# A change to a kernel

A Trainium2 kernel in raw Bass. Each change is traced through the code before it is run; then its result is given, and at the end why.

## The inputs

From the reference program:

~~~python
D_MODEL = 1024
BATCH = 1
SEQ = 512
DEPTH = 1
GRID_W = 64
CTX_LEN = 256
D_MIX = D_MODEL
RET_HEADS = 4
RET_WIDTH = D_MIX // 2
RET_DK = RET_WIDTH // RET_HEADS
RET_DV = RET_WIDTH // RET_HEADS
GLA_HEADS = 4
GLA_WIDTH = D_MIX - RET_WIDTH
GLA_DV = GLA_WIDTH // GLA_HEADS
GLA_DK = GLA_DV // 2
GLA_RANK = 16
GLA_GATE_NORM = 16.0
CHUNK = 64
ROPE_BASE = 10000.0
N_KEYS = 128
N_EXPERTS = N_KEYS * N_KEYS
PEER_HEADS = 8
PEER_TOPK = 16
PEER_DQ = 256
PEER_BLOCK = 128
N_MOD = 6
EPS = 1e-6
IN_SIZES = (RET_WIDTH, RET_WIDTH, RET_WIDTH, RET_WIDTH,
            GLA_HEADS * GLA_DK, GLA_HEADS * GLA_DK, GLA_WIDTH, GLA_WIDTH,
            GLA_RANK, GLA_RANK)
IN_COLS = sum(IN_SIZES)
F32 = jnp.float32
PLE_DIM = 256
D_MIX_2 = D_MODEL
CONV_WIDTH = D_MIX_2 // 2
CONV_HEADS = 8
POOL_WIDTH = D_MIX_2 - CONV_WIDTH
POOL_WINDOWS = (2, 4, 8, 16)
POOL_GROUP = POOL_WIDTH // len(POOL_WINDOWS)
IN_PROJ_WIDTH = 3 * CONV_WIDTH + POOL_WIDTH
CONV_K = 3
PEER_QDIM = 256
def setup_inputs(seed=0):
    out = dict(first_inputs(seed))
    for name, value in second_inputs(seed + 1).items():
        if name != "x":
            out[name + "_2"] = value
    return out
def setup_inputs(seed=0):
    import zlib
    import numpy as np
    out = dict(_drawn_inputs(seed))
    spreads = {}
    factors = {'norm1_w': 2.829,
     'gla_gk_bias_f': 3.721,
     'gla_gk_bias_b': 3.542,
     'g_ple_2': 7.811,
     'norm2_w': 2.708}
    for name, (base, spread) in spreads.items():
        noise = np.random.default_rng([zlib.crc32(name.encode()), seed]).standard_normal(out[name].shape)
        drawn = base * np.exp(spread * noise) if base else spread * noise
        out[name] = __import__('jax').numpy.asarray(drawn.astype(out[name].dtype))
    for name, factor in factors.items():
        out[name] = (out[name] * factor).astype(out[name].dtype)
    return out
~~~

## The kernel

This version passes the check below. Parts that the changes do not touch are left out, as marked.

~~~python
import numpy as np
from contextlib import ExitStack
import concourse.bass as bass
from concourse import mybir
P = 128
F32 = mybir.dt.float32
U32 = mybir.dt.uint32
ALU = mybir.AluOpType
ACT = mybir.ActivationFunctionType
AX_X = mybir.AxisListType.X
D = 1024
KT = D // P
L = 512
TT = L // P
LC = 256
TC = LC // P
HEADS = 4
DV = 128
RET_DK = 128
GLA_DK = 64
PAIRS = 2
RANK = 16
GATE_NORM = 16.0
EPS = 1e-6
GRID_W = 64
CW = 512
RING = 3
FWD, BWD = 0, 1
PH = 8
TOPK = 16
# ... lines 31 to 38 stand in the diff
TILE_ROWS = PH * TOPK
QUADS = P // 32
ALL_HEADS = 2 * N_HEADS
ALL_ROWS = 2 * N_ROWS
ALL_TILES = 2 * TT
N_PAIRS = ALL_ROWS // 2
TILE_PAIRS = TILE_ROWS // 2
WINDOWS = (2, 4, 8, 16)
PAD = 8
LOWEST = -3.0e38
EARLY = L - P - PAD
LATE = L - EARLY
WIDE = 384 + L + 256
C_IDENT, C_E32 = 0, 128
N_FIRST = 160
C_COS, C_SIN = N_FIRST, N_FIRST + L
C_AHEAD = C_SIN + L
C_BEHIND = C_AHEAD + WIDE
C_TRI = C_BEHIND + 384 + L
TRI_PREFIX, TRI_SUFFIX, TRI_AFTER, TRI_BEFORE, TRI_ONES = range(5)
C_TWICE = C_TRI + 5 * 128
C_IOTA = C_TWICE + 192
C_GRP = C_IOTA + 16
N_CONST = C_GRP + 4
VEC = [("c", 8), ("c_ctx", 8), ("b_mod", 48), ("norm1_w", 8), ("norm2_w", 8), ("g_mix_2", 8),
       ("g_ffn_2", 8), ("g_ple_2", 8), ("conv_w_2", 12), ("pool_scale_2", 4)]
VEC_AT = {}
for _name, _rows in VEC:
    VEC_AT[_name] = sum(r for n, r in VEC[:len(VEC_AT)])
N_VEC = sum(r for _, r in VEC)
W_RQ, W_RK, W_RV, W_RG, W_GQK, W_GV, W_GG, W_LR = 0, 512, 1024, 1536, 2048, 2560, 3072, 3584
CHUNKS = [(("w_mod", 0), 0), (("w_mod", CW), 1), (("w_mod", CW * 2), 2), (("w_mod", CW * 3), 3), (("w_in", W_RK), 0),
# ... lines 71 to 77 stand in the diff
CHUNK_LAST_JOB.update({("w_mod", CW * i): ("mod", i) for i in range(4)})
SUMMED_CHUNKS = (6, 7, 8, 9, 4, 5, 10, 11)
SUM_AREA = (0, 1, 2, 3, 0, 1, 0, 1)
SUM_JOB = {6: ("modT", 6), 7: ("modT", 7), 8: ("modT", 8), 9: ("modT", 9),
           4: ("g1", 0), 5: ("g1", 1), 10: ("g2", 0), 11: ("g2", 1)}
# ... lines 83 to 93 stand in the diff
    return sum(slot_of(k) == slot_of(i) for k in range(i + 1))
TIGHT = (32, 36)
def search_start(n):
    if n < N_HEADS:
        return 12 * n - 16
    early = {32: 490, 33: 500, 34: 514, 35: 528, 36: 552, 37: 564, 38: 578, 39: 592}
    return early[n] if n in early else 606 + 12 * (n - 40)
def part_dot(n, part):
    return search_start(n) + (2 * part // 3 if n in TIGHT else part)
EDGE_QUERIES = {23: 128, 54: 384}
def query_pair(n):
    if n in EDGE_QUERIES:
        return EDGE_QUERIES[n]
    return (search_start(n) - (4 if n in TIGHT else 8)) // 2
def score_pair(n):
    return query_pair(n) + (1 if n in TIGHT or n in EDGE_QUERIES else 2)
# ... lines 110 to 130 left out
def chunk_before(n):
    return max((m for m in range(n) if place_of(m) == place_of(n)), default=None)
# ... lines 133 to 144 left out
    m = np.arange(WIDE)[None, :]
    c[:, C_AHEAD:C_AHEAD + WIDE] = np.maximum(m - 384 - p, 0)
    c[:, C_BEHIND:C_BEHIND + 384 + L] = np.maximum(p + 384 - m, 0)[:, :384 + L]
    q = np.arange(P)[None, :]
    for i, tri in enumerate([p <= q, p >= q, p > q, p < q, p >= 0]):
        c[:, C_TRI + i * P:C_TRI + (i + 1) * P] = tri
    c[:, C_TWICE:C_TWICE + P] = 1 + np.eye(P)
    c[:, C_IOTA:C_IOTA + 16] = np.arange(16)
    c[:, C_E32:C_E32 + 32] = (p % 32 == np.arange(32)[None, :])
    c[:, C_GRP:C_GRP + 4] = (p // 32 == np.arange(4)[None, :])
    counts = np.zeros((4, L), np.float64)
    for g, w in enumerate(WINDOWS):
        counts[g] = np.clip(t + w // 2, 0, L) - np.clip(t - w // 2, 0, L)
    return c, (1.0 / counts).astype(np.float32)
STATS = ([("n1", t) for t in range(TT)]
         + [("nf", 0), ("nf", 1), ("gm", 0), ("gm", 1), ("nf", 2), ("gm", 2), ("gf", 0), ("nf", 3), ("gm", 3)]
# ... lines 161 to 169 stand in the diff
        self.bank, self.before, self.turn, self.last_in = [], [], 0, {}
    def add(self, name, who, bank=None):
        if bank is None:
            bank, self.turn = self.turn, (self.turn + 1) % 8
        self.bank.append(bank)
        self.before.append(self.last_in.get(bank))
        self.last_in[bank] = len(self.names)
        self.names.append(name)
        self.who.append(who)
        self.total[who] += 1
        self.rank.append(self.total[who])
    def number(self, *name):
        return self.names.index(name)
    def upto(self, n):
        return {w: sum(x == w for x in self.who[:n]) for w in "AD"}
def plan_jobs():
    jobs = PsumJobs()
    def tile(name, t, banks=(None, None), engines="AD"):
        for half, (who, bank) in enumerate(zip(engines, banks)):
            jobs.add(("nt", name, t, half), who, bank)
# ... lines 190 to 245 left out
            for s in range(TT - 1):
                jobs.add(("up", p, d, s), "D")
    for h in range(HEADS):
        for d in (FWD, BWD):
            jobs.add(("gs", h, d), "A")
    for c in range(TT):
        for odd in range(2):
            jobs.add(("go", c, odd), "A")
    jobs.add(("rg", 0), "D")
    for half in range(2):
        jobs.add(("yT", 0, half), "AD"[half])
    for n in range(2):
        jobs.add(("wo", 0, n), "D")
    tile("n1", 0, (0, 1))
    for t, bank in ((1, 6), (2, 7), (3, 5)):
        jobs.add(("rg", t), "D", bank)
# ... lines 262 to 273 stand in the diff
    for j in range(4):
        jobs.add(("cc", j), "A", 4 + 2 * (j % 2))
        jobs.add(("cv", j), "D", 5 + 2 * (j % 2))
    for g in range(4):
        jobs.add(("pu", g), "A", 4 + g)
    for j in range(4):
        jobs.add(("cb", j), "D", 4 + j)
    for g in range(4):
        jobs.add(("py", g), "A", 4 + g)
    for n in range(2):
        jobs.add(("wo2", 0, n), "D", 6 + n)
    tile("gf", 0, (6, 7))
    for n in range(2):
        jobs.add(("wo2", 1, n), "D", 6 + n)
    tile("gm", TT - 1, (6, 7))
    jobs.add(("ccL",), "A", 6)
# ... lines 290 to 295 left out
    tile("gf", 1, (6, 7), "AA")
# ... lines 297 to 299 left out
    for t in (2, 3):
        tile("gf", t, (6, 7), "AA")
# ... lines 302 to 321 left out
def build(nc, a, consts, inv_counts, out):
    jobs = plan_jobs()
    with ExitStack() as ctx:
# ... lines 325 to 400 left out
        rows = [at(ring, 2 * D * (k if k < 2 else k + 2), 2 * D) if k < 4 else at(scr, 2 * D * (k - 4), 2 * D)
                for k in range(SLOTS)]
# ... lines 403 to 478 left out
        row_in = [sem(f"row_in{i}") for i in range(SLOTS)]
        dotted, summed = sem("dotted"), sem("summed")
        xq_staged, xq_set, xq_last = sem("xq_staged"), sem("xq_set"), sem("xq_last")
# ... lines 482 to 490 left out
        def full(eng, *name):
            n = jobs.number(*name)
            eng.wait_ge(bank_ready, n + 1)
            return psum[jobs.bank[n]]
        def empty(eng, *name):
            n = jobs.number(*name)
            eng.wait_ge(emptied[jobs.who[n]], jobs.rank[n])
        def all_empty(eng, *last):
            for w, n in jobs.upto(jobs.number(*last) + 1).items():
                eng.wait_ge(emptied[w], n)
        def col_of(k):
            return (k % QUADS) * 4 + k // QUADS
        def chunk_read(eng, n):
            name, col = CHUNKS[n][0]
            if (name, col) in CHUNK_LAST_JOB:
                full(eng, *CHUNK_LAST_JOB[name, col])
            else:
                eng.wait_ge(mod_sum, SUMMED_CHUNKS.index(col // CW) + 1)
        def chunk_here(eng, n):
            eng.wait_ge(chunk_in[place_of(n)], 16 * loads_of(n))
            return chunk(n)
# ... lines 512 to 524 stand in the diff
            sp.dma_start(cols[:, :], a["cols"]).then_inc(vec_in, 16)
            sp.dma_start(const[:, 0:N_FIRST], consts[:, 0:N_FIRST]).then_inc(ident_in, 16)
            sp.dma_start(X[:, :, :], a["x"][0].rearrange("(t p) d -> p t d", p=P)).then_inc(x_in, 16)
            for c in range(4):
                load_chunk("w_mod", CW * c)
            load_chunk("w_in", W_RK)
            sp.dma_start(xc, a["ctx"][0].rearrange("(t p) d -> p t d", p=P)).then_inc(ctx_in, 16)
            sp.dma_start(lg[:, 0, 0:4], a["ret_decay_f"][0].partition_broadcast(P)).then_inc(lg_in, 16)
            sp.dma_start(lg[:, 0, 4:8], a["ret_decay_b"][0].partition_broadcast(P)).then_inc(lg_in, 16)
            load_chunk("w_mod", CW * 6)
            sp.dma_start(const[:, N_FIRST:], consts[:, N_FIRST:]).then_inc(const_in, 16)
            load_chunk("w_in", W_RQ)
            load_chunk("w_mod", CW * 7)
            load_chunk("w_in", W_RV)
            sp.dma_start(row_a[:, :], a["b_mod"][0, 2 * D:3 * D].partition_broadcast(P)).then_inc(row_a_in, 16)
            sp.wait_ge(gap_zeroed, 2)
            for d in (FWD, BWD):
                sp.dma_start(w_lr[:, :, 32 * d:32 * d + RANK],
                             a["w_in"][0].rearrange("(k p) n -> p k n", p=P)[:, :, W_LR + RANK * d:W_LR + RANK * (d + 1)]
# ... lines 544 to 549 left out
            for c in (8, 9, 4, 5, 10, 11):
                load_chunk("w_mod", CW * c)
            load_chunk("w_in", W_GQK)
            full(sp, "modT", 9)
            sp.dma_start(row_b[:, :], a["b_mod"][0, 5 * D:6 * D].partition_broadcast(P)).then_inc(row_b_in, 16)
            load_chunk("w_out", CW)
            load_chunk("w_in", W_GV)
            load_chunk("w_in", W_GG)
            load_chunk("w_in", W_RG)
            load_chunk("w_out", 0)
            w_q_rows = a["peer_w_q"][0].rearrange("(k p) n -> p k n", p=P)
            def load_block(i, w, part):
                sp.dma_start(block[i], w[:, :, part * CW:(part + 1) * CW]).then_inc(block_in[i], 16)
            full(sp, "go", TT - 1, 1)
            load_block(0, w_q_rows, 0)
            sp.dma_start(kT, a["peer_keys"]).then_inc(keys_in, 16)
            load_block(1, w_q_rows, 1)
# ... lines 567 to 575 stand in the diff
            w_q_2_rows = a["w_q_2"][0].rearrange("(k p) n -> p k n", p=P)
            CB, CC, CV, PU = range(4)
            for i, part in enumerate((CC, PU, CV)):
                sp.wait_ge(q_done, N_HEADS - PH + 2 * i + 2)
                load_block(i, w_in_2_rows, part)
            sp.wait_ge(s_done, N_HEADS)
            for i, edge in enumerate((slice(0, PAD), slice(L - PAD, L))):
                sp.dma_start(inv_edge[:, i, :, :], inv_counts[:, edge].partition_broadcast(P)).then_inc(inv_in, 16)
            sp.dma_start(pool_w, a["pool_w_2"][0].rearrange("g c d -> c g d")).then_inc(pool_w_in, 16)
            full(sp, "cv", 3)
            load_block(2, w_in_2_rows, CB)
            load_block(0, w_o_2_rows, 0)
            full(sp, "pu", 3)
            load_block(1, w_o_2_rows, 1)
            full(sp, "cb", 3)
            load_block(2, w_q_2_rows, 1)
# ... lines 592 to 626 left out
        def _(pool):
# ... lines 628 to 632 left out
                    v = g_p[2 * h + d]
                    sign = 1 if d == FWD else -1
                    nc.gpsimd.affine_select(out=v, in_=v, pattern=[[0, TT], [sign, P]], compare_op=ALU.is_ge, fill=0.0,
                                            base=0, channel_multiplier=-sign).then_inc(p_masked, 1)
            def zero_pads():
                pool.wait_ge(idx_packed, N_HEADS)
                pool.wait_ge(s_done, N_HEADS)
                nc.gpsimd.memset(z_pad[:, 0:1], 0.0).then_inc(pads_zeroed, 1)
                for i in range(2):
                    nc.gpsimd.memset(u_pad[i][:, 0:PAD], 0.0).then_inc(pads_zeroed, 1)
            for i in range(ALL_ROWS):
                n, k, slot = i // TOPK, i % TOPK, slot_of(i)
                if k == 0:
                    pool.wait_ge(idx_packed, n + 1)
                if previous(i) is not None:
                    pool.wait_ge(summed, previous(i) + 1)
# ... lines 649 to 659 stand in the diff
                                             ).then_inc(row_in[slot], 16)
                if i == N_ROWS - 120:
                    zero_pads()
        @program.tensor
        def _(pe):
            state_pe = {"job": 0}
            def opened(*name):
                n = jobs.number(*name)
                if jobs.before[n] is not None:
                    empty(pe, *jobs.names[jobs.before[n]])
                return psum[jobs.bank[n]]
            def begin(*name):
                n = state_pe["job"]
                assert jobs.names[n] == name, (jobs.names[n], name)
                state_pe["job"] += 1
                return opened(*name)
            def mm(o, lhsT, rhs, i, n):
                return nc.tensor.matmul(o, lhsT, rhs, start=(i == 0), stop=(i == n - 1))
            def use_chunk(name, c0):
                return chunk_here(pe, chunk_number(name, c0))
            def tile_rows(name, t):
                i = DIAGS.index((name, t))
                pe.wait_ge(t_diag, i + 1)
                for half in range(2):
                    o = begin("nt", name, t, half)
                    for k in range(4):
                        c0 = (4 * half + k) * P
                        last = mm(o[:, k * P:(k + 1) * P], X[:, t, c0:c0 + P], tile_diag[:, i % 3, :], 0, 1)
                    last.then_inc(bank_ready, 1)
# ... lines 689 to 702 left out
            def to_cols(names, src, w, n, ready=None):
                for j, name in enumerate(names):
                    o = begin(*name)
                    for k in range(KT):
                        if ready is not None and j == 0:
# ... lines 708 to 711 left out
            def modulation(c):
                w = use_chunk("w_mod", CW * c)
# ... lines 714 to 738 left out
            def turned(name, k, src, tiles):
# ... lines 740 to 748 left out
            for k in range(4):
                turned(("norm", 0, k), k, xr, TT)
# ... lines 751 to 754 left out
            for k in range(4, KT):
                turned(("norm", 0, k), k, xr, TT)
            w = use_chunk("w_in", W_RK)
            to_cols([("rk", h) for h in range(HEADS)], hT, w, L, ("norm", 0))
            to_cols([("rq", h) for h in range(HEADS)], hT, use_chunk("w_in", W_RQ), L)
# ... lines 760 to 763 left out
            for k in range(KT):
                turned(("normc", k), k, xc, TC)
# ... lines 766 to 777 left out
            w = use_chunk("w_in", W_RV)
# ... lines 779 to 805 left out
            w = use_chunk("w_in", W_GQK)
# ... lines 807 to 818 left out
            w = use_chunk("w_in", W_GV)
            to_rows([("gv", t) for t in range(TT)], hT, w, TT)
            to_rows([("gvc", t) for t in range(TC)], hTc, w, TC)
            w_gg = use_chunk("w_in", W_GG)
# ... lines 823 to 825 left out
            for p in range(PAIRS):
                for d in (FWD, BWD):
# ... lines 828 to 842 left out
                    def gate_rows(first, last):
                        for k in range(first, last):
# ... lines 845 to 905 left out
            w_rg = use_chunk("w_in", W_RG)
            def ret_gate_part(t, first, last):
                o = psum[jobs.bank[jobs.number("rg", t)]]
                if first == 0:
# ... lines 910 to 912 left out
                for k in range(first, last):
# ... lines 914 to 926 left out
            def project(name, t, w, halves=(0, 1)):
                for n in halves:
                    o = begin(name, t, n)
                    for k in range(KT):
                        last = mm(o[:, :], yT[:, k, t * P:(t + 1) * P], w[n][:, k, :], k, KT)
                    last.then_inc(bank_ready, 1)
# ... lines 933 to 939 left out
            def scores_q(n):
                h = n % PH
                if h == 0:
                    for half in range(2):
                        empty(pe, "nt", "n1" if n < N_HEADS else "gf", n // PH % TT, half)
# ... lines 945 to 977 left out
            def add_row(i, first=False):
                if first:
                    pe.wait_ge(x_added, 1)
                    pe.wait_ge(xq_set, 3)
                g, at_tile = i % QUADS, i // 2 % TILE_PAIRS
                pe.wait_ge(spread_set, i + 1)
                for c in range(2):
                    last = nc.tensor.matmul(psum[2 + c][32 * g:32 * g + 32, :], spread[:, i % 8, :],
                                            rows[slot_of(i)][:, D + c * CW:D + (c + 1) * CW],
                                            start=(at_tile < 2), stop=(at_tile >= TILE_PAIRS - 2))
                last.then_inc(summed, 1)
            def add_pair(p):
                it, at_tile = p // TILE_PAIRS, p % TILE_PAIRS
                if at_tile == 0:
                    pe.wait_ge(x_added, it + 1)
                    pe.wait_ge(xq_set, 3 * it + 3)
                if at_tile == TILE_PAIRS - 2 and it + 1 < ALL_TILES:
                    add_row(2 * p)
                    next_quads(it + 1, 1)
                    add_row(2 * p + 1)
                    next_quads(it + 1, 2)
                else:
# ... lines 1000 to 1009 stand in the diff
                    if it == 3:
                        empty(pe, "nt", "gm", 1, 0)
                        empty(pe, "nt", "gm", 1, 1)
                    if it == 7:
                        empty(pe, "gate", 1, 0)
                        empty(pe, "gate", 1, 1)
                if g == 3:
                    pe.wait_ge(dotted, it * TILE_ROWS)
                    quad_rows(it, g, 0)
                else:
                    if g > 0:
                        pe.wait_ge(xq_set, 3 * it + g)
                    quad_rows(it, g, 6)
            def sums(first, last, beside):
                heads = range(4, ALL_HEADS)
                query_at = {query_pair(n): n for n in heads}
                score_at = {score_pair(n): n for n in range(3, ALL_HEADS)}
                move_at = {move_pair(n): n for n in range(2, ALL_HEADS)}
                for p in range(first, last):
# ... lines 1029 to 1042 left out
                    if p in beside:
                        beside[p]()
            def project_part(name, t, w, part, n=1):
                o = begin(name, t, n) if part == 0 else psum[jobs.bank[jobs.number(name, t, n)]]
                for k in range(KT // 2 * part, KT // 2 * (part + 1)):
                    last = mm(o[:, :], yT[:, k, t * P:(t + 1) * P], w[n][:, k, :], k, KT)
                if part == 1:
                    last.then_inc(bank_ready, 1)
# ... lines 1051 to 1053 left out
            def start_first():
                w = [use_chunk("w_out", CW * n) for n in range(2)]
                empty(pe, "yT", 0, 0)
                empty(pe, "yT", 0, 1)
                project("wo", 0, w)
                ret_gate_part(1, 0, 4)
                tile_rows("n1", 0)
                ret_gate_part(1, 4, 6)
                all_empty(pe, "nt", "n1", 0, 1)
# ... lines 1063 to 1071 left out
                move_gate(0)
                for t in (1, 2, 3):
                    turn_heads(t)
                pe.wait_ge(xq_set, 2)
                quad_rows(0, 2, 2)
                quad_rows(0, 3, 0)
                empty(pe, "rg", 3)
                scores_q(1)
                scores_s(1)
                empty(pe, "yT", 1, 0)
                empty(pe, "yT", 1, 1)
                add_row(0, True)
                add_row(1)
                project("wo", 1, w, (0,))
                add_pair(1)
                move_idx(1)
# ... lines 1088 to 1094 stand in the diff
                project_part("wo", 1, w, 0)
                add_pair(7)
                return w
            def mix_products(o, w, c0, tokens):
                for k in range(KT):
                    last = mm(o, w[:, k, c0:c0 + P], hT[:, k, tokens], k, KT)
                return last
            def early_cols(name, j, i, loads):
                pe.wait_ge(block_in[i], 16 * loads)
                o = begin(name, j)
                mix_products(o[:, 0:L - P], block[i], j * P, slice(0, L - P)).then_inc(bank_ready, 1)
            def first_cols():
                for t in range(TT - 1):
                    for half in range(2):
                        empty(pe, "nt", "gm", t, half)
                pe.wait_ge(s_copied, N_HEADS)
# ... lines 1111 to 1118 left out
            def rows_after(it, name, t):
                pe.wait_ge(xq_set, 3 * it + 3)
                tile_rows(name, t)
# ... lines 1122 to 1145 left out
            def project_2(t, n):
# ... lines 1147 to 1155 left out
                project("wo2", t, block, (n,))
# ... lines 1157 to 1172 left out
            def next_project_2():
                pe.wait_ge(xq_set, 3 * TT + 3)
# ... lines 1175 to 1186 left out
                pe.wait_ge(p_in, 16)
                pe.wait_ge(s_copied, ALL_HEADS)
                pe.wait_ge(gate_packed, ALL_HEADS)
                for n in range(2):
                    o = begin("pp", t, n)
                    for k in range(2):
                        last = mm(o[:, :], pT[:, k, t * P:(t + 1) * P], w_proj[:, k, n * CW:(n + 1) * CW], k, 2)
                    last.then_inc(bank_ready, 1)
            def gate_part(t, n, part):
                if n == 0 and part == 0:
                    pe.wait_ge(w_ple_in, 16)
                    empty(pe, "nt", "gp", t, 0)
                    empty(pe, "nt", "gp", t, 1)
                o = begin("gate", t, n) if part == 0 else psum[jobs.bank[jobs.number("gate", t, n)]]
                for k in range(KT // 2 * part, KT // 2 * (part + 1)):
                    last = mm(o[:, :], hT[:, k, t * P:(t + 1) * P], w_ple[:, k, n * CW:(n + 1) * CW], k, KT)
# ... lines 1203 to 1217 stand in the diff
                      257: next_project_2, 258: lambda: project_2_part(1, 0, 1),
                      259: lambda: project_2_part(1, 1, 0), 260: lambda: project_2_part(1, 1, 1), 262: lambda: tile_rows("gm", 3),
                      264: first_late_cols, 266: lambda: late_cols("cvL", 2, 5), 269: lambda: late_cols("puL", 3, 4),
                      271: late_gates, 277: late_pools, 279: lambda: tile_rows("gf", 1),
                      282: lambda: project_2_part(2, 0, 0), 283: lambda: project_2_part(2, 0, 1),
                      285: lambda: project_2_part(2, 1, 0), 286: lambda: project_2_part(2, 1, 1),
                      288: lambda: project_2_part(3, 0, 0), 289: lambda: project_2_part(3, 0, 1),
                      291: lambda: project_2(3, 1), 295: lambda: tile_rows("gf", 2), 300: lambda: tile_rows("gf", 3),
# ... lines 1226 to 1232 stand in the diff
                for n in range(2):
                    for part in range(2):
                        beside[426 + 8 * t + 4 * n + 2 * part] = lambda t=t, n=n, part=part: gate_part(t, n, part)
            for n in range(2):
                for part in range(2):
                    beside[464 + 4 * n + 2 * part] = lambda n=n, part=part: gate_part(2, n, part)
            for j in range(4):
                if j > 0:
                    beside[199 + 4 * j] = lambda j=j: early_cols("cc", j, 0, 2)
                beside[201 + 4 * j] = lambda j=j: early_cols("cv", j, 2, 2)
                beside[215 + 2 * j] = lambda j=j: early_cols("pu", j, 1, 2)
                beside[223 + 2 * j] = lambda j=j: early_cols("cb", j, 2, 3)
            sums(8, N_PAIRS, beside)
            last_rows()
            for n in range(2):
                gate(TT - 1, n)
        @program.scalar
        def _(act):
# ... lines 1251 to 1257 left out
            def squares(first, tiles, came, n):
                act.wait_ge(came, 16)
                for t, (rows, junk) in enumerate(tiles):
                    nc.scalar.activation(junk, rows, ACT.Square, accum_out=stat[:, 0, first + t:first + t + 1]).then_inc(sumsq, 1)
                act.wait_ge(meansq, n)
                s = slice(first, first + len(tiles))
# ... lines 1264 to 1413 left out
            def quads_out(it, g, bank):
# ... lines 1415 to 1417 left out
                nc.scalar.activation(xq[g], banks[:, CW * bank:CW * bank + D], ACT.Copy).then_inc(xq_set, 1)
# ... lines 1419 to 1427 left out
            def spread_row(i):
# ... lines 1429 to 1434 left out
                if i >= 8:
                    act.wait_ge(summed, i - 7)
                nc.scalar.activation(spread[:, i % 8, :], e32g[:, i % 8, :], ACT.Copy,
                                     scale=gelu[:, h, k:k + 1]).then_inc(spread_set, 1)
            def pairs(first, last, beside):
# ... lines 1440 to 1442 left out
                for p in range(first, last):
# ... lines 1444 to 1461 left out
                    if p in beside:
                        beside[p]()
            def start_first():
                added("wo", 0)
                tile_square("n1", 0)
                tile_root("n1", 0)
                tile_out("n1", 0, in_gain, in_shift)
                empty(act, "nt", "n1", 0, 0)
                empty(act, "nt", "n1", 0, 1)
# ... lines 1471 to 1554 left out
            beside = {133: lambda: two_squares("nf", (x_added, 2)), 135: lambda: roots("nf", (0, 1)),
                      139: lambda: two_squares("gm", (x_new, 1)), 141: lambda: roots("gm", (0, 1)),
                      145: lambda: tile_out("gm", 0, mix_gain, no_shift), 149: lambda: tile_out("gm", 1, mix_gain, no_shift),
                      193: lambda: square_of("nf", 2, x_added, 4), 194: lambda: tile_root("nf", 2),
                      195: lambda: square_of("gm", 2, x_new, 3), 196: lambda: tile_root("gm", 2),
                      198: lambda: tile_out("gm", 2, mix_gain, no_shift), 233: all_pool_rows,
                      238: lambda: opening_square("wo2", "gf", 0), 239: lambda: tile_root("gf", 0),
                      241: lambda: tile_out("gf", 0, ffn_gain, no_shift),
                      257: lambda: square_of("nf", 3, x_added, 5), 258: lambda: tile_root("nf", 3),
                      259: lambda: square_of("gm", 3, x_new, 4), 260: lambda: tile_root("gm", 3),
                      263: lambda: opening_square("wo2", "gf", 1), 264: lambda: tile_out("gm", 3, mix_gain, no_shift),
                      265: lambda: tile_root("gf", 1), 266: late_c, 271: late_u, 278: late_rows,
                      281: lambda: tile_out("gf", 1, ffn_gain, no_shift),
                      290: lambda: opening_square("wo2", "gf", 2), 292: lambda: tile_root("gf", 2),
                      296: lambda: opening_square("wo2", "gf", 3), 297: lambda: tile_out("gf", 2, ffn_gain, no_shift),
                      298: lambda: tile_root("gf", 3), 302: lambda: tile_out("gf", 3, ffn_gain, no_shift),
                      389: lambda: two_squares("gp", (x_added, TT + 2)), 391: lambda: roots("gp", (0, 1)),
                      395: lambda: tile_out("gp", 0, ple_gain, no_shift), 399: lambda: tile_out("gp", 1, ple_gain, no_shift),
                      433: lambda: gates(0), 441: lambda: gates(1), 454: lambda: gated_square(0), 456: lambda: tile_root("fin", 0),
                      451: lambda: square_of("gp", 2, x_added, TT + 4), 453: lambda: tile_root("gp", 2),
# ... lines 1575 to 1581 stand in the diff
            for j in range(4):
                beside[201 + 4 * j] = lambda j=j: gate_cols(j)
                beside[217 + 2 * j] = lambda j=j: pool_cols(j)
            start_first()
            pairs(8, N_PAIRS, beside)
            nc.scalar.activation(stat[:, 2, 0:1], stat[:, 1, 0:1], ACT.Sqrt)
            act.wait_ge(x_added, 2 * TT + 2)
            nc.scalar.activation(hT[:, :, 0:P], X[:, 3, :].rearrange("p (k d) -> p k d", d=P), ACT.Square,
                                 accum_out=tstat[:, 0, 3:4]).then_inc(t_sq, 1)
            tile_out("gp", 3, ple_gain, no_shift)
            tile_root("gp", 3)
            act.wait_ge(t_rstd, STATS.index(("gp", 3)) + 1)
            for n in range(2):
                o = full(act, "gate", 3, n)
                nc.scalar.activation(ple_gate[:, 3, n, :], o[:, :], ACT.Sigmoid, scale=tstat[:, 3, 3:4]).then_inc(emptied["A"], 1)
                if n == 1:
                    nc.scalar.activation(stat[:, 2, 1:2], stat[:, 1, 1:2], ACT.Sqrt)
# ... lines 1599 to 1603 left out
        def _(dve):
            V = nc.vector
            dve.sem_inc(x_added, 1)
            def scale_rows(first, tiles, n):
                s = slice(first, first + len(tiles))
                dve.wait_ge(sumsq, first + len(tiles))
# ... lines 1610 to 1613 left out
                for t, (src, dst) in enumerate(tiles):
                    V.tensor_scalar(dst, src, stat[:, 3, first + t:first + t + 1], None, ALU.mult).then_inc(rows_scaled, 1)
# ... lines 1616 to 1631 left out
            def tile_out(name, t, gains, shifts):
                o = full(dve, "nt", name, t, 1)
                for k in range(4):
                    dst, src = hT[:, 4 + k, t * P:(t + 1) * P], o[:, k * P:(k + 1) * P]
                    if shifts is None:
# ... lines 1637 to 1648 left out
                V.tensor_copy(mod_rows[:, c % 2, :], o[:, :]).then_inc(emptied["D"], 1)
# ... lines 1650 to 1695 left out
            def sum_chunk(c):
                i = SUMMED_CHUNKS.index(c)
                w, total = chunk_here(dve, chunk_number("w_mod", CW * c)), chunk_sum[SUM_AREA[i]]
# ... lines 1699 to 1739 left out
                V.tensor_tensor(r, o[:, :], r, ALU.add).then_inc(emptied["D"], 1)
# ... lines 1741 to 1755 left out
                    V.tensor_tensor(r_p[:, j, :], o[:, :], m, ALU.mult).then_inc(emptied["D"], 1)
# ... lines 1757 to 1784 left out
                V.tensor_scalar(la[:, t, :], o[:, :], 0.0, 1.0 / GATE_NORM, ALU.min, ALU.mult).then_inc(emptied["D"], 1)
# ... lines 1786 to 1796 left out
                V.tensor_copy(gv[:, t, :], o[:, :]).then_inc(emptied["D"], 1)
            head_roots(0)
            o = full(dve, "gvc", 1)
            V.tensor_copy(gvc[:, 1, :], o[:, :]).then_inc(emptied["D"], 1)
# ... lines 1801 to 1809 left out
                    V.tensor_copy(G, o[:, :]).then_inc(emptied["D"], 1)
# ... lines 1811 to 1825 left out
                    V.tensor_copy(state[64:128, i, c, :], o[64:128, DV:2 * DV]).then_inc(emptied["D"], 1)
# ... lines 1827 to 1851 left out
                V.tensor_copy(yT[:, HEADS:KT, t * P:(t + 1) * P], o.rearrange("p (h v) -> p h v", v=DV)).then_inc(emptied["D"], 1)
# ... lines 1853 to 1866 left out
            def add_projection(layer, name, t, halves=(0, 1)):
                for n in halves:
                    o, x = full(dve, name, t, n), X[:, t, n * CW:(n + 1) * CW]
                    if layer == 0:
                        V.tensor_tensor(o[:, :], o[:, :], row_a[:, n * CW:(n + 1) * CW], ALU.mult).then_inc(wo_mul, 1)
                        dve.wait_ge(wo_mul, PROJECTED.index((t, n)) + 1)
                    V.tensor_tensor(x, o[:, :], x, ALU.add).then_inc(emptied["D"], 1)
# ... lines 1874 to 1948 left out
            def route_parts(n, first, last):
                for part in range(first, last):
                    route(n, part)
            def pack_idx(n):
                dve.wait_ge(idx_moved, n + 1)
                if n >= IDX_HEADS:
                    dve.wait_ge(summed, (n + 1 - IDX_HEADS) * TOPK)
# ... lines 1956 to 1963 left out
            def dot(i):
                n, k, g, it = i // TOPK, i % TOPK, i % QUADS, i // TILE_ROWS
                if i % TILE_ROWS < QUADS:
                    if g < 3:
                        dve.wait_ge(xq_set, 3 * it + g + 1)
                    else:
                        dve.wait_ge(xq_last, it + 1)
                dve.wait_ge(row_in[slot_of(i)], 16 * slot_round(i))
                u = rows[slot_of(i)][:, 0:D]
                V.tensor_tensor_reduce(u, u, xq[g], 1.0, 0.0, ALU.mult, ALU.add, dots[:, n % 2, k:k + 1]).then_inc(dotted, 1)
            def dots_of(first, last, beside):
# ... lines 1975 to 1979 left out
                for i in range(first, last):
# ... lines 1981 to 1983 left out
                    if i in beside:
                        beside[i]()
# ... lines 1986 to 1989 left out
            def add_output(it):
                t = it % TT
                dve.wait_ge(summed, (it + 1) * TILE_ROWS)
# ... lines 1993 to 2001 left out
            def start_first():
                gains, shifts = (lambda k: gain[:, 2, k:k + 1]), (lambda k: mod[:, 3 * KT + k, 0:1])
                add_projection(0, "wo", 0)
                tile_stats("n1", 0)
                tile_out("n1", 0, gains, shifts)
# ... lines 2007 to 2021 left out
                add_projection(0, "wo", 1, (0,))
# ... lines 2023 to 2048 left out
                V.tensor_tensor(z[:, 1:1 + L - P], o[:, 0:L - P], c_gate[:, j % 2, :], ALU.mult).then_inc(emptied["D"], 1)
# ... lines 2050 to 2081 left out
                V.tensor_tensor(yT[:, j, 0:EARLY], o[:, 0:EARLY], mix[:, j, 0:EARLY], ALU.mult).then_inc(emptied["D"], 1)
# ... lines 2083 to 2128 left out
                                    ALU.mult).then_inc(late_step, 1)
                    V.scalar_tensor_tensor(yT[:, 4 + g, EARLY:L - PAD], win_late[g][:, 0, s0:s0 + P], 1.0 / w,
                                           u_late[:, g, PAD:PAD + P], ALU.mult, ALU.subtract).then_inc(late_step, 1)
                dve.wait_ge(late_step, 25)
                V.tensor_tensor(yT[:, 4:8, L - PAD:L], yT[:, 4:8, L - PAD:L], u_late[:, :, PAD + P:PAD + LATE], ALU.subtract
                                ).then_inc(late_pooled, 1)
            ple_gain = lambda k: col("g_ple_2", k)
            def add_gated(t, n):
                empty(dve, "gate", t, n)
                o, x = full(dve, "pp", t, n), X[:, t, n * CW:(n + 1) * CW]
                V.tensor_tensor(o[:, :], o[:, :], ple_gate[:, t, n, :], ALU.mult).then_inc(ple_mul, 1)
                dve.wait_ge(ple_mul, 2 * t + n + 1)
                V.tensor_tensor(x, o[:, :], x, ALU.add).then_inc(emptied[jobs.who[jobs.number("pp", t, n)]], 1)
            def final(t):
                dve.wait_ge(row_b_in, 32)
                tile_final("fin", t, row_b[:, :], out_ready)
# ... lines 2145 to 2153 stand in the diff
                      388: lambda: tile_mean("nf", 2), 390: lambda: mid_final(2), 393: lambda: tile_mean("gm", 2),
                      395: lambda: tile_rstd("gm", 2), 398: lambda: tile_out("gm", 2, mix_gain, None),
                      463: lambda: two_gate_convs(0), 464: lambda: two_gate_convs(2),
                      473: lambda: second(0, 0), 477: lambda: second(0, 1), 479: lambda: tile_mean("gf", 0),
                      481: lambda: tile_rstd("gf", 0), 484: lambda: tile_out("gf", 0, ffn_gain, None),
                      516: lambda: tile_mean("nf", 3), 518: lambda: mid_final(3), 520: lambda: second(1, 0),
                      521: lambda: tile_mean("gm", 3), 523: lambda: tile_rstd("gm", 3), 524: lambda: second(1, 1),
                      527: lambda: tile_out("gm", 3, mix_gain, None), 529: lambda: tile_mean("gf", 1),
                      533: lambda: tile_rstd("gf", 1), 537: late_inputs, 547: late_conv, 548: late_gate, 549: late_windows,
                      551: late_pool, 570: lambda: second(2, 0), 576: lambda: second(2, 1), 582: lambda: second(3, 0),
                      583: lambda: tile_mean("gf", 2), 587: lambda: tile_rstd("gf", 2), 588: lambda: second(3, 1),
                      595: lambda: tile_mean("gf", 3), 599: lambda: tile_rstd("gf", 3),
                      781: lambda: two_means("gp"), 785: lambda: two_rstd("gp"),
                      797: lambda: tile_out("gp", 0, ple_gain, None), 805: lambda: tile_out("gp", 1, ple_gain, None),
                      903: lambda: add_gated(0, 0), 906: lambda: add_gated(0, 1),
                      911: lambda: tile_mean("fin", 0), 915: lambda: final(0),
                      905: lambda: tile_mean("gp", 2), 909: lambda: tile_rstd("gp", 2),
                      921: lambda: add_gated(1, 0), 923: lambda: add_gated(1, 1), 925: lambda: tile_out("gp", 2, ple_gain, None),
# ... lines 2172 to 2178 stand in the diff
                beside[407 + 8 * j] = lambda j=j: conv(j)
                beside[437 + 4 * j] = lambda j=j: pool_window(j)
            start_first()
            dots_of(8, ALL_ROWS, beside)
            add_output(ALL_TILES - 1)
            tile_mean("gp", 3)
            tile_out("gp", 3, ple_gain, None)
            tile_rstd("gp", 3)
            last = STATS.index(("fin", 3))
            add_gated(3, 0)
            dve.wait_ge(t_sq, last + 1)
            V.tensor_scalar(last_sq[:, 2:3], last_sq[:, 0:1], 1.0 / D, EPS, ALU.mult, ALU.add).then_inc(last_mean, 1)
            add_gated(3, 1)
            dve.wait_ge(last_mean, 1)
            dve.wait_ge(t_sq, last + 2)
            V.scalar_tensor_tensor(tstat[:, 1, 3:4], last_sq[:, 1:2], 1.0 / D, last_sq[:, 2:3], ALU.mult, ALU.add
# ... lines 2195 to 2201 left out
_INPUTS = ["x", "ctx", "w_mod", "b_mod", "w_in", "ret_decay_f", "ret_decay_b", "gla_gk_up_f", "gla_gk_bias_f",
           "gla_gk_up_b", "gla_gk_bias_b", "w_out", "peer_w_q", "norm_f_w", "w_in_2", "pool_w_2", "w_o_2", "w_q_2",
# ... lines 2204 to 2221 left out
~~~

## The check

Each version is built for the chip and then run in the instruction-level simulator with its race detector on. The run must end, and the outputs must be finite and agree with the reference within bounds. A version can fail by a data race, a semaphore race, a deadlock, NaN or inf, wrong values, a read of memory that it has not written, or a refusal by the build. The simulator fills memory that was never written with NaN and refuses most reads of bytes that still belong to an earlier tile.

## Change 1, to the kernel above

~~~diff
--- before.py
+++ after.py
@@ -31,8 +31,7 @@
 NKEYS = 128
 PQ = PH * 2 * P
 SLOTS = 8
-HALF_LEFT = 80
-ALL_LEFT = 176
+HALF_LEFT = 46
 N_HEADS = TT * PH
 IDX_HEADS = 16
 N_ROWS = N_HEADS * TOPK
@@ -71,7 +70,7 @@
           (("w_mod", CW * 6), 4), (("w_in", W_RQ), 1), (("w_mod", CW * 7), 3), (("w_in", W_RV), 2), (("w_mod", CW * 8), 4),
           (("w_mod", CW * 9), 3), (("w_mod", CW * 4), 1), (("w_mod", CW * 5), 3), (("w_mod", CW * 10), 1),
           (("w_mod", CW * 11), 3), (("w_in", W_GQK), 0), (("w_out", CW), 2), (("w_in", W_GV), 1), (("w_in", W_GG), 0),
-          (("w_in", W_RG), 1), (("w_out", 0), 0), (("w_out_again", 0), 0)]
+          (("w_in", W_RG), 1), (("w_out", 0), 0)]
 PLACES = 5
 CHUNK_LAST_JOB = {("w_in", W_RK): ("rkc", 1), ("w_in", W_RV): ("rvc", TC - 1), ("w_in", W_RQ): ("rq", HEADS - 1),
                   ("w_in", W_GQK): ("gkc",), ("w_in", W_GV): ("gvc", TC - 1), ("w_in", W_GG): ("gg", 3)}
@@ -83,11 +82,11 @@
 def slot_of(i):
     if i < 2:
         return 4 + i
+    if i < 10:
+        return (6, 7, 4, 5)[(i - 2) % 4]
     if i < HALF_LEFT:
-        return (6, 7, 4, 5, 0, 1)[(i - 2) % 6]
-    if i < ALL_LEFT:
-        return (6, 7, 4, 5, 2, 3)[(i - HALF_LEFT) % 6]
-    return (6, 7, 4, 5, 2, 3, 0, 1)[(i - ALL_LEFT) % SLOTS]
+        return (6, 7, 4, 5, 0, 1)[(i - 10) % 6]
+    return (2, 3, 6, 7, 4, 5, 0, 1)[(i - HALF_LEFT) % SLOTS]
 def previous(i):
     return max((k for k in range(i) if slot_of(k) == slot_of(i)), default=None)
 def slot_round(i):
@@ -161,9 +160,9 @@
          + [("gf", t) for t in (1, 2, 3)]
          + [("gp", 0), ("gp", 1), ("gp", 2), ("fin", 0), ("fin", 1), ("fin", 2), ("gp", 3), ("fin", 3)])
 DIAGS = [s for s in STATS if s[0] not in ("nf", "fin") and s != ("gp", TT - 1)]
-PROJECTED = ((0, 0), (0, 1), (1, 0), (1, 1), (2, 1), (3, 1), (2, 0), (3, 0))
+PROJECTED = ((0, 0), (0, 1), (1, 0), (2, 0), (3, 0), (1, 1), (2, 1), (3, 1))
 ROUTE_PARTS = 12
-LAST_HALVES = ((2, 1, 6), (3, 1, 7), (2, 0, 6), (3, 0, 7))
+LAST_HALVES = ((1, 0, 6), (2, 0, 7), (3, 0, 6), (1, 1, 7), (2, 1, 6), (3, 1, 7))
 class PsumJobs:
     def __init__(self):
         self.names, self.who, self.rank, self.total = [], [], [], {"A": 0, "D": 0, "P": 0}
@@ -262,12 +261,9 @@
     for t in (1, 2, 3):
         for half in range(2):
             jobs.add(("yT", t, half), "AD"[half], 6 + half)
-    for n in range(2):
-        jobs.add(("wo", 1, n), "D", 6 + n)
-    tile("n1", 1, (6, 7), "AA")
     for t, n, bank in LAST_HALVES:
         jobs.add(("wo", t, n), "D", bank)
-    for t in (2, 3):
+    for t in (1, 2, 3):
         tile("n1", t, (6, 7), "AA")
     for t in range(TT - 1):
         tile("gm", t, (6, 7))
@@ -512,13 +508,10 @@
         program = ctx.enter_context(nc.Block())
         @program.sync
         def _(sp):
-            wide = {"w_mod": a["w_mod"][0], "w_in": a["w_in"][0], "w_out": a["w_out"][0],
-                    "w_out_again": a["w_out"][0]}
+            wide = {"w_mod": a["w_mod"][0], "w_in": a["w_in"][0], "w_out": a["w_out"][0]}
             def load_chunk(name, c0):
                 n = chunk_number(name, c0)
-                if name == "w_out_again":
-                    full(sp, "wo", 1, 0)
-                elif chunk_before(n) is not None:
+                if chunk_before(n) is not None:
                     chunk_read(sp, chunk_before(n))
                 sp.dma_start(chunk(n), wide[name].rearrange("(k p) n -> p k n", p=P)[:, :, c0:c0 + CW]
                              ).then_inc(chunk_in[place_of(n)], 16)
@@ -567,9 +560,7 @@
             load_block(2, w_q_rows, 2)
             sp.wait_ge(y_done, TT)
             load_block(3, w_q_rows, 3)
-            sp.wait_ge(summed, max(i for i in range(HALF_LEFT) if slot_of(i) < 2) + 1)
-            load_chunk("w_out_again", 0)
-            all_empty(sp, "wo", TT - 1, 0)
+            all_empty(sp, "wo", TT - 1, 1)
             sp.dma_start(row_a[:, :], a["norm_f_w"].partition_broadcast(P)).then_inc(row_a_in, 16)
             w_in_2_rows = a["w_in_2"][0].rearrange("(k p) n -> p k n", p=P)
             w_o_2_rows = a["w_o_2"][0].rearrange("(k p) n -> p k n", p=P)
@@ -649,11 +640,9 @@
                 elif slot in (6, 7):
                     full(pool, "yT", TT - 1, 1)
                 elif slot in (0, 1):
-                    full(pool, "wo", 1, 0)
+                    full(pool, "wo", TT - 1, 0)
                 elif slot in (2, 3):
                     full(pool, "wo", TT - 1, 1)
-                if i >= ALL_LEFT and slot in (0, 1) and previous(i) < HALF_LEFT:
-                    full(pool, "wo", TT - 1, 0)
                 table = a["peer_rows"] if i < N_ROWS else a["expert_rows_2"]
                 nc.gpsimd.indirect_dma_start(rows[slot], None, table,
                                              bass.IndirectOffsetOnAxis(idx_v[:, n % IDX_HEADS, col_of(k):col_of(k) + 1], 0)
@@ -1000,10 +989,7 @@
                     add_row(2 * p)
                     add_row(2 * p + 1)
             def next_quads(it, g):
-                if g == 0 and it == 1:
-                    empty(pe, "wo", 2, 1)
-                    empty(pe, "wo", 3, 1)
-                elif g == 0:
+                if g == 0:
                     name, t = ("n1", 3) if it < TT else (("gf", 0) if it == TT else ("gf", 3))
                     for half in range(2):
                         empty(pe, "nt", name, t, half)
@@ -1088,7 +1074,9 @@
                 move_gate(1)
                 scores_q(2)
                 scores_s(2)
+                project("wo", 2, w, (0,))
                 add_batch(1)
+                project("wo", 3, w, (0,))
                 add_batch(2)
                 scores_q(3)
                 add_pair(6)
@@ -1203,15 +1191,8 @@
                 if part == 1:
                     last.then_inc(bank_ready, 1)
             w = start_first()
-            def first_half_again(part):
-                if part == 0:
-                    pe.wait_ge(xq_set, 6)
-                    use_chunk("w_out_again", 0)
-                project_part("wo", 2, w, part, 0)
-            beside = {21: lambda: tile_rows("n1", 1), 81: lambda: tile_rows("n1", 2), 86: lambda: tile_rows("n1", 3),
+            beside = {24: lambda: tile_rows("n1", 1), 27: lambda: tile_rows("n1", 2), 30: lambda: tile_rows("n1", 3),
                       8: lambda: project_part("wo", 1, w, 1),
-                      70: lambda: first_half_again(0), 72: lambda: first_half_again(1),
-                      74: lambda: project_part("wo", 3, w, 0, 0), 76: lambda: project_part("wo", 3, w, 1, 0),
                       145: lambda: rows_after(2, "gm", 0), 149: lambda: tile_rows("gm", 1), 197: lambda: rows_after(3, "gm", 2),
                       199: first_cols, 232: early_pool,
                       234: lambda: project_2(0, 0), 236: lambda: project_2(0, 1), 240: lambda: tile_rows("gf", 0),
@@ -1226,7 +1207,7 @@
                       395: lambda: rows_after(TT + 2, "gp", 0), 399: lambda: tile_rows("gp", 1),
                       450: lambda: products(0), 457: lambda: products(1), 461: lambda: rows_after(2 * TT - 1, "gp", 2),
                       472: lambda: products(2), 489: lambda: products(TT - 1)}
-            for t, first in ((2, 26), (3, 32)):
+            for t, first in ((2, 13), (3, 18)):
                 beside[first] = lambda t=t: project_part("wo", t, w, 0)
                 beside[first + 2] = lambda t=t: project_part("wo", t, w, 1)
             for t in range(2):
@@ -1575,7 +1556,7 @@
                       461: lambda: tile_out("gp", 2, ple_gain, no_shift),
                       463: lambda: gated_square(1), 465: lambda: tile_root("fin", 1), 471: lambda: gates(2),
                       478: lambda: gated_square(2), 480: lambda: tile_root("fin", 2)}
-            for t, first, turned in ((1, 14, 22), (2, 76, 82), (3, 79, 87)):
+            for t, first, turned in ((1, 14, 25), (2, 20, 28), (3, 26, 32)):
                 beside[first] = lambda t=t: opening_square("wo", "n1", t)
                 beside[first + 2] = lambda t=t: tile_root("n1", t)
                 beside[turned] = lambda t=t: tile_out("n1", t, in_gain, in_shift)
@@ -2145,9 +2126,9 @@
             ffn_gain = lambda k: col("g_ffn_2", k)
             def second(t, n):
                 add_projection(1, "wo2", t, (n,))
-            beside = {24: lambda: add_projection(0, "wo", 1, (1,)), 62: lambda: add_projection(0, "wo", 2, (1,)),
-                      74: lambda: add_projection(0, "wo", 3, (1,)), 150: lambda: add_projection(0, "wo", 2, (0,)),
-                      158: lambda: add_projection(0, "wo", 3, (0,)),
+            beside = {8: lambda: add_projection(0, "wo", 2, (0,)), 12: lambda: add_projection(0, "wo", 3, (0,)),
+                      24: lambda: add_projection(0, "wo", 1, (1,)), 36: lambda: add_projection(0, "wo", 2, (1,)),
+                      46: lambda: add_projection(0, "wo", 3, (1,)),
                       269: lambda: two_means("nf"), 273: lambda: mid_final(0), 274: lambda: mid_final(1),
                       281: lambda: two_means("gm"), 285: lambda: two_rstd("gm"),
                       297: lambda: tile_out("gm", 0, mix_gain, None), 305: lambda: tile_out("gm", 1, mix_gain, None),
@@ -2172,7 +2153,7 @@
                       929: lambda: tile_mean("fin", 1), 933: lambda: final(1),
                       950: lambda: add_gated(2, 0), 952: lambda: add_gated(2, 1),
                       959: lambda: tile_mean("fin", 2), 963: lambda: final(2)}
-            for t, first in ((1, 31), (2, 155), (3, 163)):
+            for t, first in ((1, 31), (2, 43), (3, 54)):
                 beside[first] = lambda t=t: tile_mean("n1", t)
                 beside[first + 4] = lambda t=t: tile_rstd("n1", t)
             for j in range(4):
~~~

### Trace

1. The hunks, in order.
 - `HALF_LEFT` becomes 46 and `ALL_LEFT` goes.
 - `CHUNKS` loses `("w_out_again", 0)`.
 - `slot_of` has a new map: row slots 0,1 and 2,3 in `ring`, 4 to 7 in `scr`.
 - `PROJECTED` is reordered, and `LAST_HALVES` is reordered and gains (1, 0, 6) and (1, 1, 7) (banks 6, 7; `wo_mul`). In `plan_jobs` the six `wo` halves now come before all `n1` tiles.
 - SP loses the second load of w_out half 0, and the `row_a` reload waits on `wo` (3,1).
 - Pool: slots 0,1 wait for `wo` (3,0), and the `ALL_LEFT` wait goes.
 - PE `next_quads`: the special case `it == 1` goes. `start_first` gains two `project` calls. The PE `beside` dict moves `n1` to 24, 27, 30 and parts of `wo` to 13, 15, 18, 20.
 - ACT `beside`: the tuples become `(1, 14, 25), (2, 20, 28), (3, 26, 32)`.
 - DVE `beside`: `add_projection` at 8, 12, 24, 36, 46; mean/rstd at 31/35, 43/47, 54/58.

2. Slots by hand. Rows 0,1 take 4,5; rows 2 to 9 take 6,7,4,5,6,7,4,5; rows 10 to 15 take 6,7,4,5,0,1. Row 45 has (45-10)%6 = 5, slot 1. Rows 46, 47 take 2,3 and row 48 takes 6; the last row, 2*512-1 = 1023, has 977%8 = 1, slot 3. `previous(i)` searches real history, so each reuse waits on `summed`: row 6 on row 2 (>= 3), row 12 on row 8 (>= 9). The count is derived from the same function and stays consistent.

3. Is w_out overwritten too soon? `rows` puts slots 0,1 at ring offsets 0 and 2D, and slots 2,3 at 4*2D and 5*2D. A chunk is 8*512 = 4096 elements, two rows, so slots 0,1 lie on place 0 (`w_out` 0) and 2,3 on place 2 (`w_out` CW). The last reader of half 0 is `wo` (3,0), and `full(pool, "wo", TT - 1, 0)` covers it; the last reader of half 1 is `wo` (3,1), also waited for. Since the rows never take place 0 before then, the second load is not needed. Closed.

4. Job order on PE. Jobs are (1,0), (2,0), (3,0), (1,1), (2,1), (3,1), then n1 1, 2, 3. PE issues `project("wo", 1, w, (0,))`, `project("wo", 2, ...)`, `project("wo", 3, ...)`, part 0 of (1,1), part 1 at pair 8, (2,1) at 13/15, (3,1) at 18/20, n1 at 24, 27, 30. The assertion in `begin` is met.

5. Does `project("wo", 2, w, (0,))` read yT before it is written? No explicit wait names tile 2. The begin of (1,0) on bank 6 waits for `("yT", 3, 0)` emptied by A, and the begin of (2,0) on bank 7 waits for `("yT", 3, 1)` emptied by D. Both counts are cumulative and include the tile 2 jobs. Closed by `opened`.

6. DVE order. The adds run (1,0) in start, (2,0) at 8, (3,0) at 12, (1,1) at 24, (2,1) at 36, (3,1) at 46. `PROJECTED` has the same order, so the `wo_mul` counts 3 to 8 match, and the emptied D ranks follow job order too. PE begins (3,1) on bank 7 at pair 18 (rows 36,37) and needs (1,1) emptied at dot 24: DVE gets there first. `add_projection` (3,1) at dot 46 needs PE pair 20, rows 40,41: available.

7. `row_a` is replaced after `all_empty(sp, "wo", TT - 1, 1)`. (3,1) is the last projection that multiplies by it, so that closes.

8. Statistics. ACT squares n1 3 after pair 26 (rows 52,53) and DVE takes the mean after dot 54. Could ACT need dot 55? The grouping of the gelu is in left-out lines. The margin of two also stands at ACT root 194 (row 388) against `mid_final(2)` at 390, with the same residue modulo 16. Nothing printed makes this a failure.

9. Bank 6/7 chain for the `n1` tiles, each declared `"AA"`, so ACT empties both halves. n1 1 begins at PE pair 24 and needs (2,1) and (3,1) emptied by DVE at 36 and 46: fine. n1 2 begins at 27 and needs n1 1 emptied by ACT, `tile_out` at 25: fine. n1 3 begins at 30 and needs n1 2 emptied by ACT, intended at 28.

10. Are the ACT keys distinct? Running the loop by hand:
 - t=1: `beside[14]` square, `beside[16]` root, `beside[25]` tile_out.
 - t=2: `beside[20]` square, `beside[22]` root, `beside[28]` tile_out of tile 2.
 - t=3: `beside[26]` square, `beside[first + 2]` = `beside[28]` root of tile 3, `beside[32]` tile_out.
 The third trip assigns key 28 again. `beside` is a dict holding one callable per key, so `tile_out("n1", 2, in_gain, in_shift)` is dropped. The old tuples gave 14,16,22 / 76,78,82 / 79,81,87, all distinct.

11. Does anything else empty n1 tile 2? The printed DVE calls to `tile_out` for "n1" are for tile 0 in `start_first` only; the DVE loop has just `tile_mean` and `tile_rstd`. After key 25, ACT's next A-job in this dict is key 32, tile 3. Thus `emptied["A"]` stays at the rank reached by n1 1.

12. Consequence. PE at pair 30 calls `tile_rows("n1", 3)`; `begin("nt", "n1", 3, 0)` waits through `empty(pe, "nt", "n1", 2, 0)` for a rank that A never reaches. ACT's next release is `tile_out("n1", 3)` at pair 32, which needs `bank_ready` from the very matmul PE has not issued. PE stops after row 61 is summed, so Pool's waits on `summed` stop as well. The cycle does not depend on timing.

13. Remaining dicts. PE's new keys 13, 15, 18, 20, 24, 27, 30 and 8 are distinct; DVE's 8, 12, 24, 36, 46 and 31, 35, 43, 47, 54, 58 are distinct. `next_quads(1, 0)` would wait for n1 3 to be emptied, which is safe for banks 6 and 7 but now also unreachable.

14. Weighing. The slots, weight halves, `wo_mul` counts and job order are consistent. The overwritten ACT key 28 is certain on every schedule, and it blocks PE at pair 30, before a stale hT tile 2 could be used for the queries of head 16 (pair 84). The forecast is that instructions wait on each other for ever.

Verdict before the run: it deadlocks (chance of passing: 3 in 100).

### Result

The version deadlocked.

~~~text
DeadlockException: Deadlock detected!
simulate(): machine quiescent with 49 timeline(s) still parked — deadlock:
  core 0 I-119: parked on SemWait { wait: SyncWait { sync_type: semaphore, id: 192, ant_name: Some("q_done"), wait_mode: sem_ge_imm, wait_value: Some(26), wait_reg: None }, receive_overhead_ns: 0 }
  core 0 I-13333: parked on SemWait { wait: SyncWait { sync_type: semaphore, id: 100, ant_name: Some("bank_ready"), wait_mode: sem_ge_imm, wait_value: Some(174), wait_reg: None }, receive_overhead_ns: 8 }
  core 0 I-22102: parked on SemWait { wait: SyncWait { sync_type: semaphore, id: 195, ant_name: Some("s_copied"), wait_mode: sem_ge_imm, wait_value: Some(8), wait_reg: None }, receive_overhead_ns: 11 }
  core 0 I-477: parked on SemWait { wait: SyncWait { sync_type: semaphore, id: 188, ant_name: Some("summed"), wait_mode: sem_ge_imm, wait_value: Some(63), wait_reg: None }, receive_overhead_ns: 8 }
[cut]
~~~

## Trying a fix

Steps 10 to 12 found it. `summed` 63 is row 62, the first after the PE's stop at pair 30; `q_done` 26 is the SP's first `w_in_2` block wait. The job of `bank_ready` 174 and the cut lines remain unidentified. Tile 3's root needs its own key.

~~~diff
--- before.py
+++ after.py
@@ -1559,5 +1559,5 @@
             for t, first, turned in ((1, 14, 25), (2, 20, 28), (3, 26, 32)):
                 beside[first] = lambda t=t: opening_square("wo", "n1", t)
-                beside[first + 2] = lambda t=t: tile_root("n1", t)
+                beside[first + 1] = lambda t=t: tile_root("n1", t)
                 beside[turned] = lambda t=t: tile_out("n1", t, in_gain, in_shift)
             for j in range(4):
~~~

The nine ACT keys become 14, 15, 25, 20, 21, 28, 26, 27, 32, so `tile_out("n1", 2)` survives and PE can open tile 3. Each root still follows its square, as 193 and 194 do, and the DVE means at 31, 43 and 54 need nothing later from ACT in the printed lines. Left-out gelu grouping could still delay tile 3's mean, and the deadlock may have hidden a race in the new row slots. Chance of passing: 82 in 100.

The patched version passed the check.

The pass bears out the cause: with nine distinct ACT keys, tile 2's `tile_out` is emitted and the race feared in the row slots did not show. The patch cures the fault. It also moves the roots of tiles 1 and 2, which did not collide, one pair earlier; the body of `tile_root` is left out, so what its waits then meet rests on the run. Moving only tile 2's `turned` key is another place, untried. The patched version was not run on a chip.

## Why change 1 failed

A Python dict keeps one callable per key, so a repeated key drops an earlier call without an error. As the plan declares the later n1 tiles `"AA"`, PE waits for both halves on `emptied["A"]`, and no printed DVE call stands in for the lost release. Before the change, tile 2's `turned` key, 82, differed from tile 3's root key, 81. These are ordinary semaphore waits in the program, so a chip would hang too.

The trace in hindsight. The forecast of a deadlock was right. Step 10 decided it by running the third trip of the loop, and steps 11 and 12 followed the missing release to PE. Step 1 was too wide in "before all `n1` tiles": the six halves come before tiles 1 to 3, while tile 0 is planned earlier, after `wo` 0. Step 8 rested on left-out gelu grouping; the patched version keeps tile 3's square at pair 26 and its mean at dot 54 and passes, so that margin holds in the simulator. It also keeps the new slot map, the `wo` order and the single load of w_out half 0, which supports the closures in steps 2 to 7 there.

To carry over. When a change retimes loop-filled entries of a dict of callables keyed by step, expand every computed key, offsets such as `first + 2` included, and check for repeats; then check that each planned PSUM job still has its emptying call.
